# Hybrid attention and delta-rule layer with product-key expert lookup

A Trainium2 kernel in Tile, and a series of changes to it. Each change is traced through the code, then its result is given.

The kernel walks the sequence of 1024 rows in eight tiles of 128 rows, grouped by GROUPS, and runs each group through named lanes: P projects and stores to rec, D runs the delta rule, M runs windowed attention, O projects out and scores queries, R and G choose experts. Each lane has its own SBUF pool and PSUM banks, with rings of slots per tag (RINGS, XBUFS, WBUFS, BANKS); G shares the pools of R. The tensor engine forms products and transposes in one-bank mm tiles, the scalar and vector engines evacuate and normalise them, and DMAs carry intermediates through DRAM tiles such as rec, neard, x1d and h2d. Sparse tiles go through the down and up experts row by row, and tiles 2 to 5 go through dense() after fx.close() has released the lane pools. Dependencies between tile accesses and slot releases order the engines, while cur_priority steers which ready work goes first.

## The inputs

The reference program's inputs, by name, type and shape:

~~~text
x: float32 [1, 1024, 1024]
c: float32 [1, 1024]
w_ada: float32 [1, 1024, 6144]
b_ada: float32 [1, 6144]
norm1_gain: float32 [1, 1024]
w_in: float32 [1, 1024, 3592]
attn_q_gain: float32 [1, 64]
attn_k_gain: float32 [1, 64]
attn_rel_bias: float32 [1, 8, 257]
attn_out_gain: float32 [1, 512]
dn_conv_w: float32 [1, 4, 1536]
dn_a_log: float32 [1, 4]
dn_dt_bias: float32 [1, 4]
dn_out_gain: float32 [1, 128]
w_out: float32 [1, 1024, 1024]
norm2_gain: float32 [1, 1024]
peer_w_query: float32 [1, 1024, 2048]
peer_query_gain: float32 [1, 256]
peer_sub_keys_1: float32 [1, 128, 128]
peer_sub_keys_2: float32 [1, 128, 128]
peer_expert_down: float32 [1, 16384, 1024]
peer_expert_up: float32 [1, 16384, 1024]
~~~

## The kernel

This version passes the check below. Parts that the changes do not touch are left out, as marked.

~~~python
from contextlib import ExitStack
import numpy as np
import concourse.bass as bass
import concourse.tile as tile
from concourse import mybir
from concourse._compat import with_exitstack
import concourse._compat as _compat
def _quiet(msg, *args, **kwargs):
    pass
_compat.warn_once_per_call_stack = _quiet
try:
    bass.log.warn_once_per_call_stack = _quiet
except Exception:
    pass
F = mybir.dt.float32
BF = mybir.dt.float16
R = mybir.dt.float32r
I32 = mybir.dt.int32
U32 = mybir.dt.uint32
AF = mybir.ActivationFunctionType
OP = mybir.AluOpType
AX = mybir.AxisListType
PSUM = bass.MemoryType.PSUM
P = 128
D = 1024
S = 1024
NT = S // P
KD = D // P
AH, AD = 8, 64
DH, DD = 4, 128
PH, TOPK, NK = 8, 16, 128
NSLOT = PH * TOPK
EPS = 1e-6
BIG = 1e30
DENSE = (2, 3, 4, 5)
FRONT = {0: [('d', 0), ('u', 0)], 1: [('d', 1)]}
LATE = [('u', 1, 1), ('d', 6), ('u', 6, 1), ('d', 7), ('u', 7)]
SPARSE = tuple(t for t in range(NT) if t not in DENSE)
CT = len(DENSE)
T = CT * P
SCN = 4
NROW = 3
NMORE = 4
RINGS = {'P': 4, 'D': 12, 'M': 4, 'O': 3, 'R': 2, 'G': 6}
XBUFS = {'P': 1, 'O': 2}
WBUFS = {'P': 4, 'O': 3}
STEP = 10000
PRI = {'P': -2000, 'D': -15000, 'M': -16000, 'O': -5000, 'R': 0, 'G': 5000, 'A': 60000, 'U': 59000, 'C': 2000000}
SPREAD = {('P', 0): 'PR', ('D', 0): 'DDO'}
LAYOUT = 'acc more upp rawp wd dn hc gp'
DBUFS = dict(acc=1, more=NMORE, wd=SCN + 1, upp=SCN, hc=1, gp=3, dn=2, rawp=3)
FIRST = {'P': 1000, 'D': 1000, 'M': 1000, 'O': 1000, 'R': 1000, 'G': 1000}
NEARP = 3000
ADAP = 5000
SHIFT = {}
SLOPE = {}
BANKS = dict(P=2, D=2, M=1, O=2, R=1)
GQ = 8
GROUPS = [[0], [1, 2], [3, 4], [5, 6], [7]]
STARTS = [0, 16, 24] + [32 + 4 * k for k in range(5)] + [52 + k for k in range(8)]
LEVELS = (1, 2, 4, 8, 16, 32, 64)
def constants():
    i = np.arange(P)
    m, n = i[:, None], i[None, :]
    parts = [m == n, m <= n, m > n, np.where(n >= m, 0.0, -BIG)]
    for s in LEVELS:
        parts.append((m // (2 * s) == n // (2 * s)) & ((m // s) % 2 == 0) & ((n // s) % 2 == 1))
    parts.append(np.broadcast_to(np.arange(TOPK), (P, TOPK)))
    parts.append(np.broadcast_to(np.asarray(STARTS), (P, TOPK)))
    parts.append(np.ones((P, 1)))
    parts.append(np.broadcast_to(np.arange(P), (P, P)))
    return np.concatenate([np.asarray(x, np.float32) for x in parts], axis=1)
def lay_out(inp):
    g = {k: np.asarray(v) for k, v in inp.items()}
# ... lines 75 to 83 left out
    o["qk_gain"] = np.stack([np.tile(g["attn_q_gain"][0], 2), np.tile(g["attn_k_gain"][0], 2)], axis=1)
    rb = g["attn_rel_bias"][0]
    at = np.clip(np.arange(P)[:, None] + 128 - np.arange(256)[None, :], -128, 128) + 128
    o["attn_rel_bias"] = rb[:, at].transpose(1, 0, 2)
    o["far_bias"] = np.broadcast_to(rb[:, 256], (P, AH))
    o["mix_gain"] = np.concatenate([g["attn_out_gain"][0].reshape(4, P).T,
# ... lines 90 to 101 left out
    o["shape_consts"] = constants()
    return {k: np.ascontiguousarray(v) for k, v in o.items()}
@with_exitstack
def hybrid_layer(ctx, tc, a, out):
    nc = tc.nc
    V, A_, PE, G, SP = nc.vector, nc.scalar, nc.tensor, nc.gpsimd, nc.sync
    cpool = ctx.enter_context(tc.tile_pool(name="cpool", bufs=1))
    rows = ctx.enter_context(tc.tile_pool(name="rows", bufs=NROW))
    apool = ctx.enter_context(tc.tile_pool(name="apool", bufs=2))
    keep = ctx.enter_context(tc.tile_pool(name="keep", bufs=3))
    fx = ctx.enter_context(ExitStack())
    pools_ = {}
    for n in "ROKMDP":
        pools_[n] = fx.enter_context(tc.tile_pool(name="lane" + n, bufs=1))
    fpool = pools_["K"]
    pools_["G"] = pools_["R"]
    banks = {n: fx.enter_context(tc.tile_pool(name="banks" + n, bufs=BANKS[n], space=PSUM)) for n in "ROMDP"}
    banks["G"] = banks["R"]
    cur = ["P"]
    spread, turn = [""], [0]
    where = {}
    def lane(name, base, f, *args, tile_=None):
        keep_ = cur[0], tc.cur_priority
        cur[0], tc.cur_priority = name, where.get((name, base), base)
        spread[0] = SPREAD.get((name, tile_), "")
        r = f(*args)
        where[name, base] = tc.cur_priority
        cur[0], tc.cur_priority = keep_
        spread[0] = ""
        return r
    def mm():
        tags = spread[0] or cur[0]
        turn[0] += 1
        return banks[tags[turn[0] % len(tags)]].tile([P, 512], F, name="mm", tag="mm")
    def lt(shape, dt, name, bufs, tag=None):
        return pools_[cur[0][0]].tile(list(shape), dt, name=name, tag=(tag or name) + cur[0], bufs=bufs)
    def rg(shape=(P, 512), dt=F):
        return lt(shape, dt, "rg", RINGS[cur[0]])
    def x4(name, shape=(P, D), dt=F):
        return lt(shape, dt, name, XBUFS[cur[0]], "x")
    def sm(n):
        return lt([P, n], F, f"s{n}", 4)
    def wtile(name):
        return lt([P, 4, 256], F, name, WBUFS[cur[0]], "w")
    rows_ = lambda t: slice(t * P, (t + 1) * P)
    def const(name, shape, pool=fpool, src=None):
        t = pool.tile(list(shape), F, name=name)
        SP.dma_start(t, a[name] if src is None else src)
        return t
    cT = const("c", [P, KD])
    g1T = const("norm1_gain", [P, KD])
    g2T = const("norm2_gain", [P, KD], pools_["O"])
    NL = len(LEVELS)
    kr = pools_["R"].tile([P, 2 * TOPK + 1 + P], F, name="kr")
    SP.dma_start(kr, a["shape_consts"][:, (4 + NL) * P:])
    ones_col = kr[:, 2 * TOPK:2 * TOPK + 1]
    ident = cpool.tile([P, P], F, name="ident")
    SP.dma_start(ident, a["shape_consts"][:, 0:P])
    sc = fpool.tile([P, KD], F, name="sc")
    A_.activation(sc, cT, AF.Silu)
    def load_w(name, n):
        ws = []
        for hf in range(2):
            w = wtile("w")
            SP.dma_start(w, a[name][n][:, 4 * hf:4 * hf + 4])
            ws += [w[:, k, :] for k in range(4)]
        return ws
# ... lines 169 to 187 left out
    def cols(dst, q0, modr, gain=None):
        for n in range(2):
            ps = mm()
            r = slice(32 * (q0 + n), 32 * (q0 + n) + 1)
            for j in range(4):
                PE.matmul(ps[:, j:j + 1], modr[r, j * P:(j + 1) * P], ones_col[r, :], start=True, stop=True,
                          skip_group_check=True)
            h = slice(4 * n, 4 * n + 4)
            if gain is None:
                V.tensor_copy(dst[:, h], ps[:, 0:4])
            else:
                V.scalar_tensor_tensor(dst[:, h], ps[:, 0:4], 1.0, gain[:, h], op0=OP.add, op1=OP.mult)
    sh1, a1 = (fpool.tile([P, KD], F, name=n) for n in ("sh1", "a1"))
    sh2, a2 = (pools_["O"].tile([P, KD], F, name=n) for n in ("sh2", "a2"))
# ... lines 202 to 206 left out
    def store_row(dst, q0, modr):
        for n in range(2):
            r = slice(32 * (q0 + n), 32 * (q0 + n) + 1)
            SP.dma_start(gated[dst:dst + 1, n * 512:(n + 1) * 512], modr[r, :])
    def gate_row(dst, which, cs=slice(0, D)):
        SP.dma_start(dst, gated[which:which + 1, cs].to_broadcast([P, cs.stop - cs.start]))
        return dst
    def ada_rest():
        modr = ada_bank(1)
        store_row(0, 0, modr)
        cols(sh2, 2, modr)
        yield
        modr = ada_bank(2)
        cols(a2, 0, modr, g2T)
        store_row(1, 2, modr)
        yield
    kc = fpool.tile([P, 3 * P], F, name="kc")
    SP.dma_start(kc, a["shape_consts"][:, P:4 * P])
    upto_m, after_m, causal = (kc[:, n * P:(n + 1) * P] for n in range(3))
    level = []
    for n in range(NL):
        raw = pools_["M"].tile([P, P], F, name="lraw", tag="lraw", bufs=1)
        SP.dma_start(raw, a["shape_consts"][:, (4 + n) * P:(5 + n) * P])
        level.append(fpool.tile([P, P], BF, name=f"level{n}"))
        V.tensor_copy(level[n], raw)
    tab16 = pools_["R"].tile([P, 2, TOPK], BF, name="tab16")
    iota_n = pools_["R"].tile([P, P], BF, name="iota_n")
    V.tensor_copy(iota_n, kr[:, 2 * TOPK + 1:])
    V.tensor_copy(tab16, kr[:, 0:2 * TOPK].rearrange("p (a b) -> p a b", a=2))
    ones_sq = fpool.tile([P, P], F, name="ones_sq")
# ... lines 237 to 241 left out
    farb = const("far_bias", [P, AH])
    mixg = const("mix_gain", [P, KD])
    convw = const("dn_conv_w", [P, 12, 4])
    alog = const("dn_a_log", [P, DH])
    dtb = const("dn_dt_bias", [P, DH])
    qgain = const("peer_query_gain", [P, 2], pools_["O"])
    skT = const("peer_sub_keys", [P, 2, NK], pools_["O"])
    def near_bias():
        for p in range(4):
            near = rg((P, 2, 256))
            SP.dma_start(near, a["attn_rel_bias"][:, 2 * p:2 * p + 2])
            for h in range(2):
                V.tensor_scalar(near[:, h, :], near[:, h, :], farb[:, 2 * p + h:2 * p + h + 1], None, op0=OP.subtract)
            V.memset(near[0:64, :, 192:256], -BIG)
            SP.dma_start(neard[:, 2 * p:2 * p + 2], near)
            yield
    farm = fpool.tile([P, 384], F, name="farm")
    V.memset(farm, 0.0)
    V.memset(farm[64:128, 0:64], -BIG)
    na = fpool.tile([P, DH], F, name="na")
    A_.activation(na, alog, AF.Exp)
    V.tensor_scalar(na, na, -1.0, None, op0=OP.mult)
    def rsqrt(ss, n, scale):
        m, t = sm(n), sm(n)
        y = sm(n)
        V.tensor_scalar(m, ss, scale, EPS, op0=OP.mult, op1=OP.add)
        V.tensor_scalar(y.bitcast(I32), m.bitcast(I32), 1, None, op0=OP.logical_shift_right)
        V.tensor_scalar(y.bitcast(I32), y.bitcast(I32), -1.0, 1597463007.0, op0=OP.mult, op1=OP.add)
        for _ in range(3):
            V.scalar_tensor_tensor(t, y, -0.5, y, op0=OP.mult, op1=OP.mult)
            V.tensor_tensor(t, t, m, OP.mult)
            V.scalar_tensor_tensor(y, t, 1.5, y, op0=OP.add, op1=OP.mult)
        return y
    def b3(ap, n):
        return ap[:, :, None].to_broadcast([P, ap.shape[1], n])
    def v3(t, h):
        return t.rearrange("p (h d) -> p h d", h=h)
    def transpose4(src):
        ps = mm()
        for n in range(4):
            PE.transpose(ps[:, n * P:(n + 1) * P], src[:, n * P:(n + 1) * P], ident)
        return ps
    Sst = [fpool.tile([P, 512], F, name=f"state{n}") for n in range(2)]
    V.memset(Sst[0], 0.0)
    hist = fpool.tile([P, 12, 3], F, name="hist")
    V.memset(hist, 0.0)
    bgall = fpool.tile([P, NT, 8], F, name="bgall")
    ROUTE = {}
    x1d = tc.dram_tile([S, D], F, name="x1d")
    h2d = tc.dram_tile([S, D], F, name="h2d")
    h2Td = tc.dram_tile([CT, P, KD, P], F, name="h2Td")
    gd = tc.dram_tile([CT * 8, 2, P, 64, 16], F, name="gd")
    rec = tc.dram_tile([7, NT, P, 512], F, name="rec")
    QB, KB, VB, ZB, QA, KA, VA = range(7)
    def natural(hT, tiles, name, blk):
        ps = {t: mm() for t in tiles}
        for hf in range(2):
            w = load_w(name, 2 * blk + hf)
            for tt, t in enumerate(tiles):
                for k in range(KD):
                    PE.matmul(ps[t][:, hf * 256:hf * 256 + 256], hT[:, k, tt * P:(tt + 1) * P], w[k],
                              start=(k == 0), stop=(k == KD - 1), skip_group_check=True)
        return ps
    def transposed(hT, W, name, blk, n):
        per = 512 // W
        w = ps = None
        for c in range(n):
            if c % 2 == 0:
                w = load_w(name, (blk * n + c) // 2)
            if c % per == 0:
                ps = mm()
            for k in range(KD):
                PE.matmul(ps[:, (c % per) * W:(c % per + 1) * W], w[k][:, (c % 2) * P:(c % 2 + 1) * P], hT[:, k, :W],
                          start=(k == 0), stop=(k == KD - 1), skip_group_check=True)
            if c % per == per - 1:
                yield c - per + 1, per, ps
    def sumsq_heads(ps, h, ss=None):
        sq = rg()
        A_.activation(sq, ps, AF.Square)
        ss = sm(h) if ss is None else ss
        V.tensor_reduce(ss, v3(sq, h), AX.X, OP.add)
        return ss
# ... lines 324 to 339 left out
    def project(tiles):
        n = len(tiles)
        W = n * P
# ... lines 343 to 378 left out
        for blk in range(3):
# ... lines 380 to 411 left out
            if blk < 2:
# ... lines 413 to 419 left out
                yield
        for blk in range(3):
            ps_ = natural(hT, tiles, "w_in", blk)
            if blk < 2:
                qs_, ss = [], sm(8 * n)
                for tt, t in enumerate(tiles):
                    qs_.append(rg())
                    A_.activation(qs_[tt], ps_[t], AF.Copy)
                    sumsq_heads(qs_[tt], AH, ss[:, 8 * tt:8 * tt + 8])
                r = rsqrt(ss, 8 * n, 1.0 / AD)
                yield
            ps_ = [ps_.pop(t) for t in tiles] if blk == 2 else None
            for tt, t in enumerate(tiles):
                if blk == 2:
                    d = rg()
                    A_.activation(d, ps_[tt], AF.Copy)
                else:
                    qn = qs_[tt]
                    V.tensor_tensor(v3(qn, AH), v3(qn, AH), b3(r[:, 8 * tt:8 * tt + 8], AD), OP.mult)
                    pt = transpose4(qn)
                    d = qn
                    A_.activation(d, pt, AF.Copy, scale=qkg[:, blk:blk + 1])
                SP.dma_start(rec[(QA, KA, VA)[blk], t], d)
                yield
        ps_ = natural(hT, tiles, "w_in", 6)
        for tt, t in enumerate(tiles):
            zs = rg()
            A_.activation(zs, ps_[t], AF.Silu)
            SP.dma_start(rec[ZB, t], zs)
            yield
    def attention(t, mixT):
        m0 = max(0, 4 - t)
        nk = 5 - m0
        oa = rg()
        for p in range(4):
            cs = slice(p * P, (p + 1) * P)
            kv = lt([P, 11, P], F, "kv", 1)
            SP.dma_start(kv[:, 0, :], rec[QA, t][:, cs])
            for n, kind in ((1, KA), (6, VA)):
                SP.dma_start(kv[:, n + m0:n + 5, :],
                             rec[kind, t - 4 + m0:t + 1, :, cs].rearrange("m p c -> p m c"))
            near = lt([P, 2, 256], F, "near", 1)
            SP.dma_start(near, neard[:, 2 * p:2 * p + 2])
            ss_, rs = [], sm(2)
            for hh in range(2):
                hp = slice(hh * 64, hh * 64 + 64)
                s = lt([P, 640], F, "sx", 2)
                init = BIG
                for lo, hi, bias in ((m0, 3, farm[:, min(m0, 2) * P:]), (max(m0, 3), 5, near[:, hh, (max(m0, 3) - 3) * P:])):
                    if lo >= hi:
                        continue
                    ps = mm()
                    PE.matmul(ps[:, :(hi - lo) * P], kv[hp, 0, :],
                              kv[hp, 1 + lo:1 + hi, :].rearrange("p m c -> p (m c)"), start=True, stop=True,
                              skip_group_check=True)
                    mf = sm(1)
                    V.tensor_tensor_reduce(s[:, lo * P:hi * P], ps[:, :(hi - lo) * P], bias, -1.0, init, OP.add,
                                           OP.min, accum_out=mf)
                    init = mf
                A_.activation(s[:, m0 * P:], s[:, m0 * P:], AF.Exp, bias=mf, scale=-1.0, accum_out=rs[:, hh:hh + 1])
                ss_.append(s)
            yield
            blocks = [(hh, m) for hh in range(2) for m in range(m0, 5)]
            PT = {}
            for b0 in range(0, len(blocks), 4):
                part = blocks[b0:b0 + 4]
                pt = mm()
                for n, (hh, m) in enumerate(part):
                    PE.transpose(pt[:, n * P:(n + 1) * P], ss_[hh][:, m * P:(m + 1) * P], ident)
                d = rg()
                A_.activation(d[:, :len(part) * P], pt[:, :len(part) * P], AF.Copy)
                for n, bm in enumerate(part):
                    PT[bm] = d[:, n * P:(n + 1) * P]
            po = mm()
            for hh in range(2):
                for m in range(m0, 5):
                    PE.matmul(po[:, hh * 64:hh * 64 + 64], PT[hh, m], kv[:, 6 + m, hh * 64:hh * 64 + 64],
                              start=(m == m0), stop=(m == 4), skip_group_check=True)
            V.reciprocal(rs, rs)
            V.tensor_tensor(v3(oa[:, cs], 2), v3(po[:, 0:P], 2), b3(rs, AD), OP.mult)
            yield
        junk = rg()
        ss = sm(1)
        A_.activation(junk, oa, AF.Square, accum_out=ss)
        r = rsqrt(ss, 1, 1.0 / 512)
        A_.activation(oa, oa, AF.Copy, scale=r)
        ps = transpose4(oa)
        for j in range(4):
            A_.activation(mixT[:, j, :], ps[:, j * P:(j + 1) * P], AF.Copy, scale=mixg[:, j:j + 1])
        yield
    def heads(f):
        ps = mm()
        for h in range(DH):
            f(ps[:, h * P:(h + 1) * P], slice(h * P, (h + 1) * P))
        return ps
    def copy(ps, scale=1.0):
        d = rg()
        A_.activation(d, ps, AF.Copy, scale=scale)
        return d
    def mul(eng, d, s, w):
        eng.tensor_tensor(v3(d, DH), v3(s, DH), w, OP.mult)
    def tri(ap):
        return ap[:, None, :].to_broadcast([P, DH, P])
    def delta(t, mixT):
        bg = bgall[:, t, :]
        beta, g = bg[:, 0:4], bg[:, 4:8]
        S0, S1 = Sst[t % 2], Sst[(t + 1) % 2]
        qn, kn, vb = rg(), rg(), rg()
        for d, kind in ((kn, KB), (qn, QB), (vb, VB)):
            SP.dma_start(d, rec[kind, t])
        ug = rg()
        V.tensor_tensor(v3(ug, DH), tri(upto_m), b3(g, P), OP.mult)
        ps = mm()
        for n, lhs in enumerate((upto_m, after_m, ones_sq)):
            PE.matmul(ps[:, 4 * n:4 * n + 4], lhs, g, start=True, stop=True, skip_group_check=True)
        e3 = lt([P, 12], F, "e3", 2)
        A_.activation(e3, ps[:, 0:12], AF.Exp)
        ps = mm()
        PE.matmul(ps, after_m, ug, start=True, stop=True)
        dec = ug
        V.tensor_tensor(v3(dec, DH), v3(ps, DH), tri(causal), OP.add)
        A_.activation(dec, dec, AF.Exp)
        kb = rg()
        mul(V, kb, kn, b3(beta, DD))
        kT = copy(transpose4(kn))
        kbT = copy(transpose4(kb))
        yield
        LT = rg()
        ps = heads(lambda o, h: PE.matmul(o, kT[:, h], kbT[:, h], start=True, stop=True, skip_group_check=True))
        V.tensor_tensor(LT, ps, dec, OP.mult)
        U = rg()
        V.tensor_tensor(v3(U, DH), v3(LT, DH), tri(level[0]), OP.mult)
        V.scalar_tensor_tensor(v3(U, DH), v3(U, DH), -1.0, tri(ident), op0=OP.mult, op1=OP.add)
        T_ = copy(transpose4(U))
        yield
        AT = rg()
        side = iter(delta_side(kb, qn, kn, e3, kT, AT, dec))
        for n in range(1, NL):
            C = rg()
            V.tensor_tensor(v3(C, DH), v3(LT, DH), tri(level[n]), OP.mult)
            Xm = copy(heads(lambda o, h: PE.matmul(o, C[:, h], T_[:, h], start=True, stop=True,
                                                   skip_group_check=True)))
            next(side, None)
            if n < NL - 1:
                p2 = heads(lambda o, h: PE.matmul(o, U[:, h], Xm[:, h], start=True, stop=True,
                                                  skip_group_check=True))
                V.tensor_tensor(T_, T_, p2, OP.subtract)
            p3 = heads(lambda o, h: PE.matmul(o, Xm[:, h], U[:, h], start=True, stop=True, skip_group_check=True))
            V.tensor_tensor(U, U, p3, OP.subtract)
            yield
        qgT = QG.pop()
        wT = copy(heads(lambda o, h: PE.matmul(o, kb[:, h], U[:, h], start=True, stop=True,
                                               skip_group_check=True)), scale=-1.0)
        def f(o, h):
            PE.matmul(o, U[:, h], vb[:, h], start=True, stop=False, skip_group_check=True)
            PE.matmul(o, wT[:, h], S0[:, h], start=False, stop=True, skip_group_check=True)
        vn = copy(heads(f))
        yield
        zs = rg()
        SP.dma_start(zs, rec[ZB, t])
        pk = heads(lambda o, h: PE.matmul(o, kn[:, h], vn[:, h], start=True, stop=True, skip_group_check=True))
        for h in range(DH):
            hs = slice(h * P, (h + 1) * P)
            V.scalar_tensor_tensor(S1[:, hs], S0[:, hs], e3[:, 8 + h:9 + h], pk[:, hs], op0=OP.mult, op1=OP.add)
        def f(o, h):
            PE.matmul(o, qgT[:, h], S0[:, h], start=True, stop=False, skip_group_check=True)
            PE.matmul(o, AT[:, h], vn[:, h], start=False, stop=True, skip_group_check=True)
        ps = heads(f)
        ob = copy(ps)
        ss = sumsq_heads(ob, DH)
        r = rsqrt(ss, DH, 1.0 / DD)
        V.tensor_tensor(v3(ob, DH), v3(ob, DH), b3(r, DD), OP.mult)
        V.tensor_tensor(ob, ob, zs, OP.mult)
        yield
        ps = transpose4(ob)
        A_.activation(mixT[:, 4:8, :], v3(ps, 4), AF.Copy, scale=mixg[:, 4:5])
        yield
    QG = []
    def scale4(d, w):
        for h in range(DH):
            hs = slice(h * P, (h + 1) * P)
            A_.activation(d[:, hs], d[:, hs], AF.Copy, scale=w[:, h:h + 1])
    def delta_side(kb, qn, kn, e3, kT, AT, dec):
        qT = copy(transpose4(qn))
        ps = heads(lambda o, h: PE.matmul(o, kT[:, h], qT[:, h], start=True, stop=True, skip_group_check=True))
        V.tensor_tensor(AT, ps, dec, OP.mult)
        yield
        scale4(qn, e3[:, 0:4])
        yield
        QG.append(copy(transpose4(qn)))
        yield
        scale4(kb, e3[:, 0:4])
# ... lines 612 to 614 left out
    def output(tiles, mixT):
        W = len(tiles) * P
        xs = []
        for t in tiles:
            xs.append(x4("x1"))
            SP.dma_start(xs[-1], a["x"][rows_(t)])
        for nb in range(2):
            ps_ = natural(mixT, tiles, "w_out", nb)
            cs = slice(nb * 512, (nb + 1) * 512)
            g1 = rg()
            gate_row(g1, 0, cs)
            for t, x in zip(tiles, xs):
                tmp = rg()
                V.tensor_tensor(tmp, ps_[t], g1, OP.mult)
                V.tensor_tensor(x[:, cs], x[:, cs], tmp, OP.add)
            yield
        h2T = lt([P, KD, 256], F, "h2T", 1)
        for tt, (t, x) in enumerate(zip(tiles, xs)):
            SP.dma_start(x1d[rows_(t)], x)
            norm_T(x, h2T, tt, a2, sh2)
            yield
            own = h2T[:, :, tt * P:(tt + 1) * P]
            if t in DENSE:
                SP.dma_start(h2Td[DENSE.index(t)], own)
            else:
                h2 = x4("h2")
                for q in range(2):
                    ps = mm()
                    for j in range(4):
                        PE.transpose(ps[:, j * P:(j + 1) * P], own[:, 4 * q + j, :], ident)
                    A_.activation(h2[:, q * 512:(q + 1) * 512], ps, AF.Copy)
                SP.dma_start(h2d[rows_(t)], h2)
            yield
            TOP[t] = (lt([P, 16, TOPK], F, "v12", 2), lt([P, 16, TOPK], U32, "i12", 2), lt([P, PH], F, "ssq", 2))
        for blk in range(4):
            for c0, per, ps in transposed(h2T, W, "peer_w_query", blk, 4):
                q, sq = rg(), rg()
                A_.activation(sq, ps, AF.Square)
                for c in range(2):
                    A_.activation(q.rearrange("p (a c w) -> p a c w", c=2, w=W)[:, :, c, :],
                                  ps.rearrange("p (a c w) -> p a c w", c=2, w=W)[:, :, c, :], AF.Copy,
                                  scale=qgain[:, c:c + 1])
                yield
                pairs = [(blk * 2 + c0 // 2 + a_, tt) for a_ in range(per // 2) for tt in range(len(tiles))]
                def part(src, n, c):
                    a_, tt = divmod(n, len(tiles))
                    at = (2 * a_ + c) * W + tt * P
                    return src[:, at:at + P]
                pq = mm()
                for n in range(2):
                    for c in range(2):
                        PE.matmul(pq[:, n:n + 1], part(sq, n, c), ones_col, start=(c == 0), stop=(c == 1),
                                  skip_group_check=True)
                for n, (hd, tt) in enumerate(pairs):
                    V.tensor_copy(TOP[tiles[tt]][2][:, hd:hd + 1], pq[:, n:n + 1])
                ps = mm()
                for n in range(2):
                    for c in range(2):
                        PE.matmul(ps[:, (2 * n + c) * P:(2 * n + c + 1) * P], part(q, n, c), skT[:, c, :], start=True,
                                  stop=True, skip_group_check=True)
                sc_ = copy(ps)
                for n, (hd, tt) in enumerate(pairs):
                    for c in range(2):
                        m = 2 * n + c
                        top16(sc_[:, m * P:(m + 1) * P], P, TOP[tiles[tt]][0][:, 2 * hd + c, :],
                              TOP[tiles[tt]][1][:, 2 * hd + c, :])
                    yield
    def top16(src, width, vals, idx):
        wk = lt([P, P], F, "wk", 2)
        V.max(vals[:, 0:8], src)
        V.max_index(idx[:, 0:8], vals[:, 0:8], src)
        V.match_replace(wk[:, :width], vals[:, 0:8], src, -3e38)
        V.max(vals[:, 8:16], wk[:, :width])
        V.max_index(idx[:, 8:16], vals[:, 8:16], wk[:, :width])
    TOP = {}
    def choose(t):
        v12, i12, ssq = TOP.pop(t)
        NC_ = 60
        v1 = v12.rearrange("p (h c) k -> p h c k", c=2)[:, :, 0, :]
        v2 = v12.rearrange("p (h c) k -> p h c k", c=2)[:, :, 1, :]
        cand = rg((P, 512))[:, :PH * NC_].rearrange("p (h n) -> p h n", h=PH)
        for c0, a0, na_, nb in ((0, 0, 1, 16), (16, 1, 2, 8), (32, 3, 5, 4), (52, 8, 8, 1)):
            V.tensor_tensor(cand[:, :, c0:c0 + na_ * nb].rearrange("p h (a b) -> p h a b", b=nb),
                            v1[:, :, a0:a0 + na_, None].to_broadcast([P, PH, na_, nb]),
                            v2[:, :, None, 0:nb].to_broadcast([P, PH, na_, nb]), OP.add)
        tv = lt([P, PH, TOPK], F, "tv", 1)
        pos = lt([P, PH, TOPK], U32, "pos", 1)
        yield
        for h in range(PH):
            top16(cand[:, h, :], NC_, tv[:, h, :], pos[:, h, :])
            if h % 2:
                yield
        i16 = lt([P, 16, TOPK], BF, "i16", 1)
        V.tensor_copy(i16, i12)
        i16 = i16.rearrange("p (h c) k -> p h c k", c=2)
        d1 = lt([P, PH, TOPK], BF, "d1", 1)
        V.tensor_copy(d1[:, :, 0:1], i16[:, :, 0, 0:1])
        V.tensor_tensor(d1[:, :, 1:], i16[:, :, 0, 1:], i16[:, :, 0, 0:TOPK - 1], OP.subtract)
# ... lines 713 to 748 left out
        if t in SPARSE:
            gt = keep.tile([P, PH, TOPK], F, name="gt", tag="gt")
# ... lines 751 to 764 left out
        idx = keep.tile([P, NSLOT], I32, name="idx", tag="idx")
# ... lines 766 to 768 left out
    GATE = {}
# ... lines 770 to 804 left out
    def row_tile(name):
        pools.append(pools.pop(0))
        return pools[-1].tile([P, D], F, name=name, tag="row")
    def down(t):
        idx, gt = ROUTE[t]
        h2 = apool.tile([P, D], F, name="h2a", tag="xa", bufs=1)
        SP.dma_start(h2, h2d[rows_(t)])
        act = apool.tile([P, NSLOT], F, name="act", tag="act", bufs=2)
# ... lines 813 to 822 left out
    def up(t):
        idx, w = ROUTE.pop(t)
        y = apool.tile([P, D], F, name="y", tag="ya", bufs=1)
# ... lines 826 to 843 left out
    def dense():
        cx = ExitStack()
        dp = {}
        for n in LAYOUT.split():
            if n.startswith("pad"):
                V.memset(cx.enter_context(tc.tile_pool(name="pad", bufs=1)).tile([P, int(n[3:])], F, name="pad")[:, 0:1], 0.0)
                continue
            dp[n] = cx.enter_context(tc.tile_pool(name=n, bufs=DBUFS[n]))
        acc, wd, upp, hc, gp, dn, rawp = (dp[n] for n in ("acc", "wd", "upp", "hc", "gp", "dn", "rawp"))
        pools.extend([dp["more"]] * NMORE)
        pyc = cx.enter_context(tc.tile_pool(name="pyc", bufs=4, space=PSUM))
        pat = cx.enter_context(tc.tile_pool(name="pat", bufs=2, space=PSUM))
        yield
        hhi = hc.tile([P, KD, T], R, name="hhi")
        hlo = hc.tile([P, KD, T], R, name="hlo")
        for n in range(CT):
            ts_ = slice(n * P, (n + 1) * P)
            raw = rawp.tile([P, KD, P], F, name="hraw", tag="raw")
# ... lines 862 to 864 left out
        yacc = acc.tile([P, CT, D], F, name="yacc")
        def split(pool, tag, src, shape):
            x = rawp.tile(shape, F, name="raw" + tag, tag="raw")
            SP.dma_start(x, src)
            hi = pool.tile(shape, R, name=tag + "hi", tag=tag + "hi")
            lo = pool.tile(shape, R, name=tag + "lo", tag=tag + "lo")
            A_.activation(hi, x, AF.Copy)
            V.tensor_tensor(lo, x, hi.bitcast(F), OP.subtract)
            return hi, lo
        for s in range(NK // SCN):
            if s % 2 == 0:
                hf, i0 = divmod(s * SCN, 64)
                gt = []
                for q in range(2):
                    gt.append(gp.tile([P, CT * 4, 2 * SCN, 16], F, name="g", tag="g"))
                    SP.dma_start(gt[q], gd[q * CT * 4:(q + 1) * CT * 4, hf, :, i0:i0 + 2 * SCN, :].rearrange("b p i n -> p b i n"))
            W, U = [], []
            for c in range(SCN):
                e = s * SCN + c
                dhi, dlo = split(dn, "d", a["peer_expert_down_t"][e], [P, KD, P])
                ps = pat.tile([P, T], F, name="at", tag="at")
# ... lines 886 to 890 left out
                g = wd.tile([P, T], F, name="gl", tag="gl", bufs=2)
# ... lines 892 to 895 left out
                whi = wd.tile([P, T], R, name="whi", tag="whi")
                wlo = wd.tile([P, T], R, name="wlo", tag="wlo")
# ... lines 898 to 902 left out
            for n in range(CT):
                ts_ = slice(n * P, (n + 1) * P)
                for hf in range(2):
                    cs = slice(hf * 512, (hf + 1) * 512)
                    ps = pyc.tile([P, 512], F, name="yc", tag="yc")
# ... lines 908 to 926 left out
    def run(gen):
        for _ in gen:
            pass
    def experts(seq):
        live = []
        for kind, t, *more in seq:
            if kind == "d":
                live.append(["A", t * STEP + PRI["A"], next, down(t)])
            else:
                live.append(["A", t * STEP + PRI["U"] + 500, next, up(t)])
            if more:
                continue
            while live:
                for item in list(live):
                    if lane(*item, live) is live:
                        live.remove(item)
    def when(name, t):
        return max(FIRST.get(name, 1000), t * SLOPE.get(name, STEP) + PRI[name] + SHIFT.get((name, t), 0))
    tc.cur_priority = 0
    for n, g in enumerate(GROUPS):
        lane("P", when("P", g[0]), run, project(g), tile_=g[0])
        if n == 0:
            with tc.issue_after(first_loads):
                lane("M", NEARP, run, near_bias())
            lane("P", ADAP, run, ada_rest())
        mixT = pools_["O"].tile([P, KD, 256], F, name="mixT", tag="mixT", bufs=1)
        for tt, t in enumerate(g):
            own = mixT[:, :, tt * P:(tt + 1) * P]
            lane("D", when("D", t), run, delta(t, own), tile_=t)
            lane("M", when("M", t), run, attention(t, own), tile_=t)
        with tc.issue_after(first_loads) if n == 0 else ExitStack():
            lane("O", when("O", g[0]), run, output(g, mixT), tile_=g[0])
        for t in g:
            lane("R", when("R", t), run, choose(t), tile_=t)
            if t in DENSE:
                lane("G", when("G", t), run, gates_dense(t), tile_=t)
            experts(FRONT.get(t, ()))
    fx.close()
    d_ = dense()
    lane("C", PRI["C"], next, d_)
    experts(LATE)
    lane("C", PRI["C"], run, d_)
def kernel(**inputs):
    import concourse.bacc as _bacc
    from concourse.bass_utils import run_bass_kernel_spmd as _run
    arrays = {f"in_{k}_dram": v for k, v in lay_out(inputs).items()}
    nc = _bacc.Bacc("TRN2", target_bir_lowering=False, num_devices=1)
    a = {k[3:-5]: nc.dram_tensor(k, v.shape, mybir.dt.from_np(v.dtype), kind="ExternalInput").ap()
         for k, v in arrays.items()}
    out = nc.dram_tensor("out_0_dram", (S, D), F, kind="ExternalOutput").ap()
    with tile.TileContext(nc, schedule_with_timeline_sim=True) as tc:
        hybrid_layer(tc, a, out)
    r = _run(nc, [arrays], core_ids=[0])
    return np.asarray(r.results[0]["out_0_dram"]).reshape(1, S, D)
~~~

## The check

Each version is built for the chip and then run in the instruction-level simulator with its race detector on. The run must end, and the outputs must be finite and agree with the reference within bounds. A version can fail by a data race (a PSUM bank conflict among them), a semaphore race, a deadlock, NaN or inf, wrong values, a read of memory that it has not written, or a refusal by the build. The simulator fills memory that was never written with NaN and refuses most reads of bytes that still belong to an earlier tile. Tile gives a tile its slot at its first write; tiles of one tag take their slots in the order in which the code first writes them, while other ready work may be reordered; a deadlock over slots is found when the kernel is built.

## Change 1, to the kernel above

~~~diff
--- before.py
+++ after.py
@@ -56,7 +56,7 @@
 SLOPE = {}
 BANKS = dict(P=2, D=2, M=1, O=2, R=1)
 GQ = 8
-GROUPS = [[0], [1, 2], [3, 4], [5, 6], [7]]
+GROUPS = [[0, 1], [2, 3], [4, 5], [6, 7]]
 STARTS = [0, 16, 24] + [32 + 4 * k for k in range(5)] + [52 + k for k in range(8)]
 LEVELS = (1, 2, 4, 8, 16, 32, 64)
 def constants():
~~~

The change regroups the eight tiles from two single tiles and three pairs into four pairs, so every group now runs project and output at width 256. Two things are to be checked: whether the two PSUM tiles that natural holds for the first group fit the banks that SPREAD gives lane P, and whether the two x slots of lane O serve x1 and h2 when both tiles are sparse.

`natural` runs `ps = {t: mm() for t in tiles}`, and `mm` advances `turn[0]` before it takes `tags[turn[0] % len(tags)]`. Group [0, 1] enters lane P with `tile_=0`, so the tags are 'PR', and two consecutive calls fall one on P and one on R. That takes one of banksP's two slots and banksR's only slot. Each tile is drained by an activation into an `rg` tile, which needs no further bank, so the next call finds its banks freed. Lanes R and G, which share banksR, are traced later. Groups that start at 2, 4 and 6 have no entry for P and use both banksP slots.

In lane O, `XBUFS` gives tag x two slots, and `xs` fills both with x1. After `SP.dma_start(x1d[rows_(t)], x)` and `norm_T(x, h2T, tt, a2, sh2)`, `output` names that x no more, so its slot is free for the same tile's h2. Each h2 is freed by its store to h2d. In groups [0, 1] and [6, 7] the first-write order x1, x1, h2, h2 never needs a third live tile.

Verdict: it passes the check.

Result: the version passed the check.

## Change 2, to the kernel above

~~~diff
--- before.py
+++ after.py
@@ -56,6 +56,7 @@
 SLOPE = {}
 BANKS = dict(P=2, D=2, M=1, O=2, R=1)
 GQ = 8
+BANKW = {"M": 384}
 GROUPS = [[0], [1, 2], [3, 4], [5, 6], [7]]
 STARTS = [0, 16, 24] + [32 + 4 * k for k in range(5)] + [52 + k for k in range(8)]
 LEVELS = (1, 2, 4, 8, 16, 32, 64)
@@ -132,7 +133,8 @@
     def mm():
         tags = spread[0] or cur[0]
         turn[0] += 1
-        return banks[tags[turn[0] % len(tags)]].tile([P, 512], F, name="mm", tag="mm")
+        tag = tags[turn[0] % len(tags)]
+        return banks[tag].tile([P, BANKW.get(tag, 512)], F, name="mm", tag="mm")
     def lt(shape, dt, name, bufs, tag=None):
         return pools_[cur[0][0]].tile(list(shape), dt, name=name, tag=(tag or name) + cur[0], bufs=bufs)
     def rg(shape=(P, 512), dt=F):
@@ -248,7 +250,7 @@
     skT = const("peer_sub_keys", [P, 2, NK], pools_["O"])
     def near_bias():
         for p in range(4):
-            near = rg((P, 2, 256))
+            near = lt((P, 2, 256), F, "near", 1)
             SP.dma_start(near, a["attn_rel_bias"][:, 2 * p:2 * p + 2])
             for h in range(2):
                 V.tensor_scalar(near[:, h, :], near[:, h, :], farb[:, 2 * p + h:2 * p + h + 1], None, op0=OP.subtract)
@@ -450,7 +452,7 @@
     def attention(t, mixT):
         m0 = max(0, 4 - t)
         nk = 5 - m0
-        oa = rg()
+        oa = lt((P, 512), F, "oa", 1)
         for p in range(4):
             cs = slice(p * P, (p + 1) * P)
             kv = lt([P, 11, P], F, "kv", 1)
@@ -481,12 +483,12 @@
             yield
             blocks = [(hh, m) for hh in range(2) for m in range(m0, 5)]
             PT = {}
-            for b0 in range(0, len(blocks), 4):
-                part = blocks[b0:b0 + 4]
+            for b0 in range(0, len(blocks), 3):
+                part = blocks[b0:b0 + 3]
                 pt = mm()
                 for n, (hh, m) in enumerate(part):
                     PE.transpose(pt[:, n * P:(n + 1) * P], ss_[hh][:, m * P:(m + 1) * P], ident)
-                d = rg()
+                d = rg((P, 384))
                 A_.activation(d[:, :len(part) * P], pt[:, :len(part) * P], AF.Copy)
                 for n, bm in enumerate(part):
                     PT[bm] = d[:, n * P:(n + 1) * P]
@@ -498,14 +500,17 @@
             V.reciprocal(rs, rs)
             V.tensor_tensor(v3(oa[:, cs], 2), v3(po[:, 0:P], 2), b3(rs, AD), OP.mult)
             yield
-        junk = rg()
+        junk = lt([P, 640], F, "sx", 2)[:, :512]
         ss = sm(1)
         A_.activation(junk, oa, AF.Square, accum_out=ss)
         r = rsqrt(ss, 1, 1.0 / 512)
         A_.activation(oa, oa, AF.Copy, scale=r)
-        ps = transpose4(oa)
-        for j in range(4):
-            A_.activation(mixT[:, j, :], ps[:, j * P:(j + 1) * P], AF.Copy, scale=mixg[:, j:j + 1])
+        for js in ((0, 1, 2), (3,)):
+            ps = mm()
+            for n, j in enumerate(js):
+                PE.transpose(ps[:, n * P:(n + 1) * P], oa[:, j * P:(j + 1) * P], ident)
+            for n, j in enumerate(js):
+                A_.activation(mixT[:, j, :], ps[:, n * P:(n + 1) * P], AF.Copy, scale=mixg[:, j:j + 1])
         yield
     def heads(f):
         ps = mm()
~~~

The change narrows lane M's PSUM tiles to 384 columns, transposes attention's blocks in threes, and moves near, oa and junk out of the rg ring. Two things are to be checked: whether every slice that lane M takes of an mm tile stays within 384 columns, and whether the four rg slots hold all the copies d that PT names until the po products have read them.

Lane M runs only `near_bias`, which takes no mm tile, and `attention`. The score products write `ps[:, :(hi - lo) * P]`: the far part runs from m0 to 3, at most 3 blocks or 384 columns, and the near part ends at 5, at most 256. `part` has at most three blocks, so `pt` uses up to 384. `po` uses 128, and the closing transposes use 384 and 128. No `SPREAD` string contains M, so only these tiles get the narrow width, and all of them stay inside it.

From tile 4 on, m0 is 0 and `blocks` has 10 entries, which makes four parts of 3, 3, 3 and 1, and four copies `d`. near, oa and junk now use the tags near, oa and sx, so the four rg slots serve `d` alone. The fourth copy empties `pt`, which frees the one bank for `po`; the po products then read all four copies and release them.

SBUF does not grow: four rg slots of 1536 bytes plus one oa of 2048 equal the former four of 2048.

Verdict: it passes the check.

Result: the version passed the check.

## Change 3, on top of change 2

~~~diff
--- before.py
+++ after.py
@@ -653,36 +653,30 @@
             TOP[t] = (lt([P, 16, TOPK], F, "v12", 2), lt([P, 16, TOPK], U32, "i12", 2), lt([P, PH], F, "ssq", 2))
         for blk in range(4):
             for c0, per, ps in transposed(h2T, W, "peer_w_query", blk, 4):
+                hd = blk * 2 + c0 // 2
                 q, sq = rg(), rg()
                 A_.activation(sq, ps, AF.Square)
                 for c in range(2):
-                    A_.activation(q.rearrange("p (a c w) -> p a c w", c=2, w=W)[:, :, c, :],
-                                  ps.rearrange("p (a c w) -> p a c w", c=2, w=W)[:, :, c, :], AF.Copy,
-                                  scale=qgain[:, c:c + 1])
+                    A_.activation(q[:, c * W:(c + 1) * W], ps[:, c * W:(c + 1) * W], AF.Copy, scale=qgain[:, c:c + 1])
                 yield
-                pairs = [(blk * 2 + c0 // 2 + a_, tt) for a_ in range(per // 2) for tt in range(len(tiles))]
-                def part(src, n, c):
-                    a_, tt = divmod(n, len(tiles))
-                    at = (2 * a_ + c) * W + tt * P
-                    return src[:, at:at + P]
                 pq = mm()
-                for n in range(2):
+                for tt, t in enumerate(tiles):
                     for c in range(2):
-                        PE.matmul(pq[:, n:n + 1], part(sq, n, c), ones_col, start=(c == 0), stop=(c == 1),
+                        PE.matmul(pq[:, tt:tt + 1], sq[:, c * W + tt * P:c * W + (tt + 1) * P], ones_col,
+                                  start=(c == 0), stop=(c == 1), skip_group_check=True)
+                for tt, t in enumerate(tiles):
+                    V.tensor_copy(TOP[t][2][:, hd:hd + 1], pq[:, tt:tt + 1])
+                ps = mm()
+                for tt in range(len(tiles)):
+                    for c in range(2):
+                        PE.matmul(ps[:, (2 * tt + c) * P:(2 * tt + c + 1) * P],
+                                  q[:, c * W + tt * P:c * W + (tt + 1) * P], skT[:, c, :], start=True, stop=True,
                                   skip_group_check=True)
-                for n, (hd, tt) in enumerate(pairs):
-                    V.tensor_copy(TOP[tiles[tt]][2][:, hd:hd + 1], pq[:, n:n + 1])
-                ps = mm()
-                for n in range(2):
+                sc_ = copy(ps)
+                for tt, t in enumerate(tiles):
                     for c in range(2):
-                        PE.matmul(ps[:, (2 * n + c) * P:(2 * n + c + 1) * P], part(q, n, c), skT[:, c, :], start=True,
-                                  stop=True, skip_group_check=True)
-                sc_ = copy(ps)
-                for n, (hd, tt) in enumerate(pairs):
-                    for c in range(2):
-                        m = 2 * n + c
-                        top16(sc_[:, m * P:(m + 1) * P], P, TOP[tiles[tt]][0][:, 2 * hd + c, :],
-                              TOP[tiles[tt]][1][:, 2 * hd + c, :])
+                        n = 2 * tt + c
+                        top16(sc_[:, n * P:(n + 1) * P], P, TOP[t][0][:, 2 * hd + c, :], TOP[t][1][:, 2 * hd + c, :])
                     yield
     def top16(src, width, vals, idx):
         wk = lt([P, P], F, "wk", 2)
~~~

The change rewrites the query loop of output to treat each chunk from transposed as one head, hd, for every tile of the group. Two things are to be checked: whether copy(ps) reads only columns that the score products have written for each group size, and whether the hd values cover all eight heads of v12, i12 and ssq in every group of GROUPS.

In group [0], `W` is 128, so `per = 512 // W` is 4 and `transposed` yields once per blk, with c0 = 0 and four chunks, which are two heads. The new loop runs `for tt in range(len(tiles))` with c in 0 and 1, so its score products write `ps[:, (2 * tt + c) * P:(2 * tt + c + 1) * P]` only at columns 0 to 255. `copy(ps)` then activates the whole 512-column tile. Columns 256 to 511 of that mm tile have no writer. The lane-O banks have already served earlier mm tiles, and `transposed` fills all 512 columns of its own. The read therefore touches bytes that still belong to an earlier tile, and the simulator refuses it.

For pairs `W` is 256, and the four products fill 512 columns. For single tiles `hd` takes only 0, 2, 4 and 6, so the odd heads of v12, i12 and ssq stay unwritten. That second fault is met later: `choose(0)` needs the results of all four blks, while the copy stands in blk 0.

On a chip the stale columns alone would do no harm, since `top16` takes only the first 256; the missing heads would.

Verdict: it reads memory that it has not written, or goes out of bounds.

Result: the version read memory that it had not written, or went out of bounds.

~~~text
RuntimeError: Attempt to read data for psum tensor mm_1699 (id: 84) accessed memory that's potentially conflicting with
  - mm_1653 (line 137, id: 82)
~~~

## Change 4, to the kernel above

~~~diff
--- before.py
+++ after.py
@@ -54,8 +54,9 @@
 ADAP = 5000
 SHIFT = {}
 SLOPE = {}
-BANKS = dict(P=2, D=2, M=1, O=2, R=1)
+BANKS = dict(P=1, D=2, M=1, O=2, R=1)
 GQ = 8
+NIDLE = 300
 GROUPS = [[0], [1, 2], [3, 4], [5, 6], [7]]
 STARTS = [0, 16, 24] + [32 + 4 * k for k in range(5)] + [52 + k for k in range(8)]
 LEVELS = (1, 2, 4, 8, 16, 32, 64)
@@ -281,6 +282,10 @@
         for n in range(4):
             PE.transpose(ps[:, n * P:(n + 1) * P], src[:, n * P:(n + 1) * P], ident)
         return ps
+    warm = fx.enter_context(tc.tile_pool(name="warm", bufs=1, space=PSUM)).tile([P, P], F, name="warm")
+    def idle_products(n):
+        for _ in range(n):
+            PE.matmul(warm, level[0], level[1], start=True, stop=True, skip_group_check=True)
     Sst = [fpool.tile([P, 512], F, name=f"state{n}") for n in range(2)]
     V.memset(Sst[0], 0.0)
     hist = fpool.tile([P, 12, 3], F, name="hist")
@@ -535,7 +540,7 @@
         e3 = lt([P, 12], F, "e3", 2)
         A_.activation(e3, ps[:, 0:12], AF.Exp)
         ps = mm()
-        PE.matmul(ps, after_m, ug, start=True, stop=True)
+        mark[0] = PE.matmul(ps, after_m, ug, start=True, stop=True).ins
         dec = ug
         V.tensor_tensor(v3(dec, DH), v3(ps, DH), tri(causal), OP.add)
         A_.activation(dec, dec, AF.Exp)
@@ -594,7 +599,7 @@
         ps = transpose4(ob)
         A_.activation(mixT[:, 4:8, :], v3(ps, 4), AF.Copy, scale=mixg[:, 4:5])
         yield
-    QG = []
+    QG, mark = [], [None]
     def scale4(d, w):
         for h in range(DH):
             hs = slice(h * P, (h + 1) * P)
~~~

The change cuts lane P to one PSUM bank, gives the freed bank to a warm tile with an uncalled idle_products, and records a delta matmul in mark. Two things are to be checked: whether natural can finish both tiles of a pair when lane P has one mm slot, and whether the banks of all lanes plus warm fit in PSUM's eight.

For group [1, 2], `SPREAD` has no entry for ('P', 1), so both `mm()` tiles of `natural` queue for banksP's single slot. The first product into the second tile waits until the first tile is released. The first tile still needs its `hf` = 1 products, and those need only the second pair of w tiles. `WBUFS` gives lane P four w slots, so the `hf` = 0 pair, which the second tile still needs, and the `hf` = 1 pair are resident together. Ready work may be reordered: the first tile runs all 16 products, an activation reads it into an rg tile, and the slot passes on. The second tile then runs its 16 products from the same four w tiles. In group [0] `natural` holds one tile.

The banks sum to 1 + 2 + 1 + 2 + 1 = 7, and `banks["G"] = banks["R"]` adds none. `warm` takes the eighth. Its pool belongs to `fx`, so it is closed before `dense` opens pyc and pat.

`idle_products` is never called, and `mark[0]` only stores an instruction that is issued in any case.

Verdict: it passes the check.

Result: the version passed the check.

## Change 5, on top of change 1

~~~diff
--- before.py
+++ after.py
@@ -648,36 +648,30 @@
             TOP[t] = (lt([P, 16, TOPK], F, "v12", 2), lt([P, 16, TOPK], U32, "i12", 2), lt([P, PH], F, "ssq", 2))
         for blk in range(4):
             for c0, per, ps in transposed(h2T, W, "peer_w_query", blk, 4):
+                hd = blk * 2 + c0 // 2
                 q, sq = rg(), rg()
                 A_.activation(sq, ps, AF.Square)
                 for c in range(2):
-                    A_.activation(q.rearrange("p (a c w) -> p a c w", c=2, w=W)[:, :, c, :],
-                                  ps.rearrange("p (a c w) -> p a c w", c=2, w=W)[:, :, c, :], AF.Copy,
-                                  scale=qgain[:, c:c + 1])
+                    A_.activation(q[:, c * W:(c + 1) * W], ps[:, c * W:(c + 1) * W], AF.Copy, scale=qgain[:, c:c + 1])
                 yield
-                pairs = [(blk * 2 + c0 // 2 + a_, tt) for a_ in range(per // 2) for tt in range(len(tiles))]
-                def part(src, n, c):
-                    a_, tt = divmod(n, len(tiles))
-                    at = (2 * a_ + c) * W + tt * P
-                    return src[:, at:at + P]
                 pq = mm()
-                for n in range(2):
+                for tt, t in enumerate(tiles):
                     for c in range(2):
-                        PE.matmul(pq[:, n:n + 1], part(sq, n, c), ones_col, start=(c == 0), stop=(c == 1),
+                        PE.matmul(pq[:, tt:tt + 1], sq[:, c * W + tt * P:c * W + (tt + 1) * P], ones_col,
+                                  start=(c == 0), stop=(c == 1), skip_group_check=True)
+                for tt, t in enumerate(tiles):
+                    V.tensor_copy(TOP[t][2][:, hd:hd + 1], pq[:, tt:tt + 1])
+                ps = mm()
+                for tt in range(len(tiles)):
+                    for c in range(2):
+                        PE.matmul(ps[:, (2 * tt + c) * P:(2 * tt + c + 1) * P],
+                                  q[:, c * W + tt * P:c * W + (tt + 1) * P], skT[:, c, :], start=True, stop=True,
                                   skip_group_check=True)
-                for n, (hd, tt) in enumerate(pairs):
-                    V.tensor_copy(TOP[tiles[tt]][2][:, hd:hd + 1], pq[:, n:n + 1])
-                ps = mm()
-                for n in range(2):
+                sc_ = copy(ps)
+                for tt, t in enumerate(tiles):
                     for c in range(2):
-                        PE.matmul(ps[:, (2 * n + c) * P:(2 * n + c + 1) * P], part(q, n, c), skT[:, c, :], start=True,
-                                  stop=True, skip_group_check=True)
-                sc_ = copy(ps)
-                for n, (hd, tt) in enumerate(pairs):
-                    for c in range(2):
-                        m = 2 * n + c
-                        top16(sc_[:, m * P:(m + 1) * P], P, TOP[tiles[tt]][0][:, 2 * hd + c, :],
-                              TOP[tiles[tt]][1][:, 2 * hd + c, :])
+                        n = 2 * tt + c
+                        top16(sc_[:, n * P:(n + 1) * P], P, TOP[t][0][:, 2 * hd + c, :], TOP[t][1][:, 2 * hd + c, :])
                     yield
     def top16(src, width, vals, idx):
         wk = lt([P, P], F, "wk", 2)
~~~

The change replaces the pairs and part indexing in output's query loop with one head, hd, per chunk and a direct loop over the tiles. Two things are to be checked: whether transposed yields exactly one head per chunk for every group in GROUPS, and whether all 512 columns of ps are written before copy(ps) reads them.

Every group in GROUPS here is a pair, so `W` is 256 and `per` is 2. For each blk `transposed` runs n = 4 chunks and yields twice, with c0 = 0 and c0 = 2. Each yield carries two chunks, the c = 0 and c = 1 halves of one head. `hd = blk * 2 + c0 // 2` therefore takes 0 to 7 over the four blks, and `2 * hd + c` covers all 16 rows of v12 and i12. The eight columns of ssq are written likewise.

The yielded tile holds c = 0 at columns 0 to 255 and c = 1 at 256 to 511, with tile tt at offset `tt * P` in each half. The two activations `q[:, c * W:(c + 1) * W]` fill all 512 columns of q, and Square fills all of sq. The score products go to `(2 * tt + c) * P`, which is 0, 128, 256 and 384, each 128 wide. All 512 columns of ps are written before `copy(ps)` reads them.

`pq` is read only at columns 0 and 1, and both are written. `top16` reads `n = 2 * tt + c`, the block that the products wrote for that tile and half.

Verdict: it passes the check.

Result: the version passed the check.

## Change 6, on top of change 2

~~~diff
--- before.py
+++ after.py
@@ -250,7 +250,7 @@
     skT = const("peer_sub_keys", [P, 2, NK], pools_["O"])
     def near_bias():
         for p in range(4):
-            near = lt((P, 2, 256), F, "near", 1)
+            near = rg((P, 2, 256))
             SP.dma_start(near, a["attn_rel_bias"][:, 2 * p:2 * p + 2])
             for h in range(2):
                 V.tensor_scalar(near[:, h, :], near[:, h, :], farb[:, 2 * p + h:2 * p + h + 1], None, op0=OP.subtract)
@@ -452,7 +452,7 @@
     def attention(t, mixT):
         m0 = max(0, 4 - t)
         nk = 5 - m0
-        oa = lt((P, 512), F, "oa", 1)
+        oa = rg()
         for p in range(4):
             cs = slice(p * P, (p + 1) * P)
             kv = lt([P, 11, P], F, "kv", 1)
@@ -488,7 +488,7 @@
                 pt = mm()
                 for n, (hh, m) in enumerate(part):
                     PE.transpose(pt[:, n * P:(n + 1) * P], ss_[hh][:, m * P:(m + 1) * P], ident)
-                d = rg((P, 384))
+                d = rg()
                 A_.activation(d[:, :len(part) * P], pt[:, :len(part) * P], AF.Copy)
                 for n, bm in enumerate(part):
                     PT[bm] = d[:, n * P:(n + 1) * P]
@@ -500,7 +500,7 @@
             V.reciprocal(rs, rs)
             V.tensor_tensor(v3(oa[:, cs], 2), v3(po[:, 0:P], 2), b3(rs, AD), OP.mult)
             yield
-        junk = lt([P, 640], F, "sx", 2)[:, :512]
+        junk = rg()
         ss = sm(1)
         A_.activation(junk, oa, AF.Square, accum_out=ss)
         r = rsqrt(ss, 1, 1.0 / 512)
~~~

The change returns near, oa and junk to lane M's rg ring, while the blocks are still transposed in threes. Two things are to be checked: whether junk gets an rg slot while oa is still needed, and whether the four rg slots hold oa together with every d that must be written before po can take lane M's one bank.

`junk = rg()` is first written after the last po products, when every copy `d` has been released. oa then holds one of the four rg slots, and junk finds another free.

oa receives its slot at its first write, `V.tensor_tensor(v3(oa[:, cs], 2), ...)` at the end of p = 0, and keeps it until the final transposes. Tiles 0 to 3 have 2, 4, 6 and 8 blocks, so at most three copies `d` beside oa. Tile 4 has m0 = 0 and 10 blocks, hence four parts. In p = 0 the four copies fill the ring, the po products read them, and oa then takes a slot.

In p = 1 oa holds one slot and the first three copies hold the other three. The fourth part is transposed into `pt`, which holds lane M's one bank until its copy is made. That copy needs an rg slot. The three earlier copies release only after the po products, and `po` needs the bank that `pt` holds. oa waits for the end of attention, beyond this p. Each step waits for the next, so the build finds a deadlock.

Verdict: it deadlocks.

Result: the version deadlocked.

~~~text
DeadlockException: Deadlock detected!
Tile x1_13556 (needed by I-13557, InstDMACopy from kernel.py::625) is waiting for a slot of tag 'xO' of pool 'laneO' (bufs=2); all of that tag's slots are held by x1_9299, x1_9301.
Tile w_9327 (needed by I-9328, InstDMACopy from kernel.py::168) is waiting for a slot of tag 'wO' of pool 'laneO' (bufs=3); all of that tag's slots are held by w_9305, w_9307, w_9325.
Tile kv_9146 (needed by I-9147, InstDMACopy from kernel.py::459) is waiting for a slot of tag 'kvM' of pool 'laneM' (bufs=1); all of that tag's slots are held by kv_9084.
Tile near_9212 (needed by I-9213, InstDMACopy from kernel.py::464) is waiting for a slot of tag 'nearM' of pool 'laneM' (bufs=1); all of that tag's slots are held by near_9150.
[cut]
~~~

## Change 7, on top of change 1

~~~diff
--- before.py
+++ after.py
@@ -503,9 +503,12 @@
         A_.activation(junk, oa, AF.Square, accum_out=ss)
         r = rsqrt(ss, 1, 1.0 / 512)
         A_.activation(oa, oa, AF.Copy, scale=r)
-        ps = transpose4(oa)
-        for j in range(4):
-            A_.activation(mixT[:, j, :], ps[:, j * P:(j + 1) * P], AF.Copy, scale=mixg[:, j:j + 1])
+        for js in ((0, 1, 2), (3,)):
+            ps = mm()
+            for n, j in enumerate(js):
+                PE.transpose(ps[:, n * P:(n + 1) * P], oa[:, j * P:(j + 1) * P], ident)
+            for n, j in enumerate(js):
+                A_.activation(mixT[:, j, :], ps[:, n * P:(n + 1) * P], AF.Copy, scale=mixg[:, j:j + 1])
         yield
     def heads(f):
         ps = mm()
~~~

The change splits the final transpose of oa in attention into two mm tiles, the first with three blocks and the second with one. Two things are to be checked: whether the second mm tile can take lane M's one bank after the first tile's copies, and whether each block reaches its own mixT row with its own mixg column.

`BANKS` gives lane M one slot, and the code writes the mm tile for `js` = (0, 1, 2) before the one for (3,). The first takes the bank once `po` of the last p has been read. Three transposes fill columns 0 to 383, and three activations copy them into mixT. These copies need only the finished transposes, `mixg` and mixT, none of which needs another lane-M bank. After the third copy the tile is released, and the second mm tile takes the bank for one transpose and one copy. The two tiles are never live together.

For the first tile n equals j, so `oa[:, j * P:(j + 1) * P]` goes to columns `n * P` and on to `mixT[:, j, :]` with `mixg[:, j:j + 1]`, for j from 0 to 2. For the second, n is 0 and j is 3: `oa[:, 384:512]` goes to columns 0 to 127 and from there to `mixT[:, 3, :]` with `mixg[:, 3:4]`. Every column that is read was written by that tile's own transposes.

The rg ring is untouched: the blocks still go in fours, so 10 blocks give three copies `d` beside oa, four slots in all.

Verdict: it passes the check.

Result: the version passed the check.

## Change 8, on top of change 5

~~~diff
--- before.py
+++ after.py
@@ -54,9 +54,10 @@
 ADAP = 5000
 SHIFT = {}
 SLOPE = {}
-BANKS = dict(P=2, D=2, M=1, O=2, R=1)
+BANKS = dict(P=1, D=2, M=1, O=2, R=1)
 GQ = 8
-GROUPS = [[0, 1], [2, 3], [4, 5], [6, 7]]
+NIDLE = 300
+GROUPS = [[0], [1, 2], [3, 4], [5, 6], [7]]
 STARTS = [0, 16, 24] + [32 + 4 * k for k in range(5)] + [52 + k for k in range(8)]
 LEVELS = (1, 2, 4, 8, 16, 32, 64)
 def constants():
~~~

The change gives lane P one PSUM bank, adds an unused NIDLE, and sets GROUPS back to two single tiles and three pairs under the one-head-per-chunk query loop. Two things are to be checked: whether natural can complete a pair with one mm slot in lane P, and whether the query loop writes every head and every column read by copy(ps) for each group size.

With banksP at one slot, a pair's two tiles in `natural` queue for it. `WBUFS` gives lane P four w slots, so both `hf` pairs are resident. The first tile can run its 16 products and be copied out, and the second follows. The banks sum to seven, so this place holds.

Groups [0] and [7] have `W` = 128. There `per` is 4, and `transposed` yields once per blk, with c0 = 0 and two heads in the tile. The query loop has only tt = 0, so its score products write `(2 * tt + c) * P` at 0 and 128, columns 0 to 255 of ps. `copy(ps)` reads all 512 columns. The upper 256 were never written for this mm tile and still belong to an earlier mm tile of lane O's two banks, so the simulator refuses the read in blk 0 of tile 0.

A second fault lies behind it: `hd` is 0, 2, 4 and 6 only, so the odd heads of v12, i12 and ssq stay unwritten. `choose(0)` reads them, but it needs all four blks, so the copy comes first. On a chip the stale columns go unused by `top16`, while the missing heads would spoil the choice.

Verdict: it reads memory that it has not written, or goes out of bounds.

Result: the version read memory that it had not written, or went out of bounds.

~~~text
RuntimeError: Attempt to read data for psum tensor mm_1698 (id: 83) accessed memory that's potentially conflicting with
  - mm_1652 (line 136, id: 81)
~~~

## Change 9, on top of change 4

~~~diff
--- before.py
+++ after.py
@@ -653,6 +653,7 @@
             TOP[t] = (lt([P, 16, TOPK], F, "v12", 2), lt([P, 16, TOPK], U32, "i12", 2), lt([P, PH], F, "ssq", 2))
         for blk in range(4):
             for c0, per, ps in transposed(h2T, W, "peer_w_query", blk, 4):
+                hd = blk * 2 + c0 // 2
                 q, sq = rg(), rg()
                 A_.activation(sq, ps, AF.Square)
                 for c in range(2):
@@ -958,6 +959,8 @@
         for tt, t in enumerate(g):
             own = mixT[:, :, tt * P:(tt + 1) * P]
             lane("D", when("D", t), run, delta(t, own), tile_=t)
+            with tc.issue_after(mark[0]):
+                lane("W", 1500000, idle_products, NIDLE * (5 if t == NT - 1 else 1))
             lane("M", when("M", t), run, attention(t, own), tile_=t)
         with tc.issue_after(first_loads) if n == 0 else ExitStack():
             lane("O", when("O", g[0]), run, output(g, mixT), tile_=g[0])
~~~

The change computes an hd in the query loop and, after each delta, issues idle_products in a low-priority lane W behind the matmul in mark[0]. Two things are to be checked: whether mark[0] holds a matmul already traced on the tensor engine at each issue_after, and whether the products' use of warm and level ends before the pools opened by dense() reuse that memory.

`lane("D", when("D", t), run, delta(t, own), tile_=t)` exhausts the generator, so `mark[0] = PE.matmul(ps, after_m, ug, ...).ins` has been executed for tile t before `tc.issue_after(mark[0])` is entered. The block traces only `PE.matmul` calls, which are on the same engine as the mark, so each edge points back to an earlier tensor instruction. Lane W calls neither `mm` nor `lt`, so it needs no pool named W. No line reads `warm`. The Trainium skill's TensorE page has matmuls start and complete in program order, so the repeated writes to `warm` are ordered.

The counts are 300 products for tiles 0 to 6 and 1500 for tile 7, all traced inside the group loop. `fx.close()` stands after that loop, and both the warm pool and `fpool`, which holds `level`, belong to `fx`. A release depends on all accessors, so tiles of `dense` that reuse those bytes wait for the last product.

The products need only `level[0]`, `level[1]`, `warm` and the mark, nothing from `dense`, so no circle forms. The `hd` set at the top of the chunk is replaced in each loop over pairs before use.

Verdict: it passes the check.

Result: the version passed the check.
